# A change to a kernel

A Trainium2 kernel in raw Bass. Each change is traced through the code before it is run; then its result is given, and at the end why.

## The inputs

From the reference program:

~~~python
D_MODEL = 1024
BATCH = 1
SEQ = 256
DEPTH = 2
SSM_WIDTH = D_MODEL // 2
SSM_GROUP = 16
SSM_GROUPS = SSM_WIDTH // SSM_GROUP
SSM_STATE = 64
ATTN_WIDTH = D_MODEL - SSM_WIDTH
ATTN_HEAD_DIM = 64
ATTN_HEADS = ATTN_WIDTH // (2 * ATTN_HEAD_DIM)
IN_COLS = SSM_WIDTH + 3 * ATTN_WIDTH
D_FF = 2752
N_EXPERTS = 8
TOP_K = 2
D_FF_EXPERT = 3584
N_DENSE = (DEPTH + 1) // 2
N_MOE = DEPTH // 2
Q_BLOCK = 128
NORM_EPS = 1e-6
STEP_MIN = 1e-3
STEP_MAX = 1e-1
kernel_name = "hymba_style_s5_diffattn_moe_encoder"
~~~

The reference program's inputs, by name, type and shape:

~~~text
x: float32 [1, 256, 1024]
g_mix: float32 [2, 1024]
w_in: float32 [2, 1024, 2048]
ssm_lambda_re: float32 [2, 2, 32, 64]
ssm_lambda_im: float32 [2, 2, 32, 64]
ssm_log_step: float32 [2, 2, 32]
ssm_b_re: float32 [2, 2, 32, 64, 16]
ssm_b_im: float32 [2, 2, 32, 64, 16]
ssm_c_re: float32 [2, 2, 32, 16, 64]
ssm_c_im: float32 [2, 2, 32, 16, 64]
ssm_d: float32 [2, 512]
w_glu: float32 [2, 512, 512]
b_glu: float32 [2, 512]
g_ssm_out: float32 [2, 512]
lambda_q1: float32 [2, 64]
lambda_k1: float32 [2, 64]
lambda_q2: float32 [2, 64]
lambda_k2: float32 [2, 64]
g_subln: float32 [2, 128]
w_out: float32 [2, 1024, 1024]
g_ffn: float32 [2, 1024]
dense_w_gate: float32 [1, 1024, 2752]
dense_w_up: float32 [1, 1024, 2752]
dense_w_down: float32 [1, 2752, 1024]
w_router: float32 [1, 1024, 8]
b_router: float32 [1, 8]
moe_w_gate: float32 [1, 8, 1024, 3584]
moe_w_up: float32 [1, 8, 1024, 3584]
moe_w_down: float32 [1, 8, 3584, 1024]
g_final: float32 [1024]
~~~

## The kernel

This version passes the check below. Parts that the changes do not touch are left out, as marked.

~~~python
import math
from contextlib import ExitStack
import numpy as np
import concourse.bass as bass
from concourse import mybir
ALU = mybir.AluOpType
ACT = mybir.ActivationFunctionType
F32 = mybir.dt.float32
F32R = mybir.dt.float32r
I32 = mybir.dt.int32
U32 = mybir.dt.uint32
AX = mybir.AxisListType
P = 128
D = 1024
KT = D // P
SEQ = 256
TT = SEQ // P
DEPTH = 2
SW = 512
FT = SW // P
GROUP, STATE = 16, 64
NG = SW // GROUP
GP = NG // 2
ST = GP * 2
PAIRS = GP // 2
NCH = SEQ // 2
HEADS, HD = 4, 64
DFF, DFF_E, NE = 2752, 3584, 8
HC = 2 * P
NC_D = -(-DFF // HC)
NC_E = DFF_E // HC
PIECE = 4 * 2 * HC
RING = 6
# ... lines 34 to 37 left out
CAP = P
# ... lines 39 to 56 left out
STEPS = max(GP + 3, ATN_AT[-1] + 3)
def beside(i):
    work = []
    for k, at in enumerate(ZQKV_AT):
        if at == i:
            work.append((f"zqkv{k}", "A"))
            if k == 0:
                work += [(f"loc{d}", "D") for d in range(2)]
    for h in range(HEADS):
        at = i - HEAD_AT[h]
# ... lines 67 to 80 left out
UNITS = ([("norm", "D"), ("norm", "A")] * 2 + [("zu", "A")] * 2 + [("bt", "A")] * PAIRS
# ... lines 82 to 93 left out
LCAP = CAP // 2
# ... lines 95 to 105 left out
def unit(l, stage, k=0):
    return l * UL + FIRST[stage] + k
# ... lines 108 to 110 left out
def bank(u):
    return RING0 + u % RINGN
# ... lines 113 to 153 left out
    at, turn, filled = {}, {}, [0] * (PLACES + ONCE)
# ... lines 155 to 164 left out
before = {}
PLACED, LANDED = placed()
def encoder(nc, x, consts, rows, params, bmat, cmat, dmat, wmix, wglu, wrouter, wdense, wmoe, tokens, out):
    with ExitStack() as ctx:
# ... lines 169 to 173 left out
        ps = ctx.enter_context(nc.psum_tensor("ps", [P, 8, 512], F32))
# ... lines 175 to 185 left out
        hT = sb("hT", [P, KT, SEQ])
# ... lines 187 to 196 left out
        exact = sb("exact", [P, P + TT * SEQ], F32R)
# ... lines 198 to 224 left out
        sb("hidden_and_picks", [P, 2 * 2 * SEQ + 2 * HC + 2 * TT * CAP])
        slots = sb("slots", [P, 2, SEQ], F32R)
# ... lines 227 to 231 left out
        xh = sb("xh", [P, KT, SEQ], F32R)
        xl = sb("xl", [P, KT, SEQ], F32R)
        hidh = sb("hidh", [P, 2, SEQ], F32R)
        hidl = sb("hidl", [P, 2, SEQ], F32R)
        hv = sb("hv", [P, 2, HC])
        pick = sb("pick", [P, 2, TT, CAP])
        wT = sb("wT", [P, 2, SEQ])
# ... lines 239 to 253 left out
        bw = sb("bw", [P, PAIRS, 2, 2, P])
        cw = sb("cw", [P, 2, ST, 64])
        loc = sb("loc", [P, PAIRS, P])
        phase = sb("phase", [P, 2, SEQ])
        turns = sb("turns", [P, 2, 2, SEQ])
        trig = sb("trig", [P, 3, 3, SEQ])
        ush = sb("ush", [P, PAIRS, NCH + 1])
        usw = sb("usw", [P, PAIRS, NCH])
# ... lines 262 to 264 left out
        uT = sb("uT", [P, FT, SEQ])
        yq = uT
        qk = sb("qk", [P, 2, HEADS, SEQ])
        cyt = sb("cyt", [P, KT + 2 * FT, SEQ])
# ... lines 269 to 271 left out
        def part(at, *shape):
            names = "abcd"[:len(shape)]
            sizes = dict(zip(names, shape))
            flat = lent[:, at * SEQ:at * SEQ + math.prod(shape) * SEQ]
# ... lines 276 to 284 left out
        btmp = lent[:, 0:8 * SEQ].rearrange("p (r d k a h) -> p r d k a h", r=2, d=2, k=PAIRS, a=2)
        qT, kT = qk[:, 0], qk[:, 1]
        wg = qk[:].rearrange("p a (f b) t -> p (a f) (b t)", b=2)
        cat, yt, th = cyt[:, 0:KT], cyt[:, KT:KT + FT], cyt[:, KT + FT:KT + 2 * FT]
        bt = cyt[:].rearrange("p (k r) (d m) -> p k r d m", k=PAIRS, d=2)
        bth = cyt[:].rearrange("p (k r) (d a j h) -> p k r d a j h", k=PAIRS, d=2, a=2, j=2)
        ident = cst[:, C_ID:C_ID + P]
        ones = cst[:, C_ONE:C_ONE + P]
        identr, distr = exact[:, 0:P], exact[:, P:P + TT * SEQ]
        names = """in_x0 in_x1 in_cst in_par in_b in_c in_glu in_wr out_done unit_done emptied_act emptied_dve act_chain
            dve_chain sumsq rstd hn_ready small_act small_dve cw_ready phase_ready frac_ready trig_ready bu_ready
            bu_read bu_turned ri_ready scanned summed c_done gin gtanh g_ready gss_done gss_root qs_ready
            score_ready sums_ready diag_ready normed cat_ready hi_done lo_done piece_done silu_done
            hv_ready turned hid_hi hid_lo dense_added lg_done routed_exp ex_done gain_in sel_ready pos_done
            tagged rows_tagged tables_ready order_ready final_ready products in_d u_zero in_ush in_usw lamb_ready in_yq in_yq_last in_id
            fsumsq frstd xh_part xl_part scale_ready dense_half hn_out in_tokens in_exact
            final_gain final_sum final_mean final_root final_inverse
            picked meta_done meta_out in_rows in_light_rows gathered xh_half xl_half xlight_done
            slots_ready acc_act acc_dve scattered added
            light_done light_silu lv_ready light_turned light_hid light_half light_act light_dve
            in_hn o_picked o_gathered o_xh o_xl o_weighed o_turned o_ready o_half o_act o_dve o_scattered o_added""".split()
        s = {n: sem(n) for n in names}
# ... lines 307 to 316 left out
        class Stack:
# ... lines 318 to 332 left out
            def walk(self, eng, step):
# ... lines 334 to 338 left out
                for j in range(8):
                    step(j, 0, *order[j])
                peeled = 0 if self.moe else 1
                with eng.Fori(1, turns - peeled) as g:
                    for j in range(2, 8):
                        step(j, g, *order[j])
                for j in range(2, 8) if peeled else ():
# ... lines 346 to 351 stand in the diff
            return slice(e, e + 1) if isinstance(e, int) else bass.ds(e, 1)
        def at_least(eng, what, n):
            if not isinstance(n, int) or n > 0:
                eng.wait_ge(s[what], n)
        @block.sync
        def _(sp):
            sp.dma_start(X[:, 0], x[:, 0]).then_inc(s["in_x0"], 16)
# ... lines 359 to 371 left out
            def spread_u(l):
                sp.wait_ge(s["u_zero"], l + 1)
                sp.wait_ge(s["emptied_act"], emptied(unit(l, "zu", 1))[1])
                for q in range(4):
                    for j in range(2):
                        to = 64 * (q % 2) + 32 * j
                        sp.dma_start(ush[to:to + 32, q // 2:PAIRS:2, j:j + NCH],
                                     uT[32 * q:32 * q + 32, :, j * NCH:(j + 1) * NCH]).then_inc(s["in_ush"], 16)
                for q in range(4):
                    for j in range(2):
                        to = 64 * (q % 2) + 32 * (1 - j)
                        sp.dma_start(usw[to:to + 32, q // 2:PAIRS:2, :],
                                     uT[32 * q:32 * q + 32, :, j * NCH:(j + 1) * NCH]).then_inc(s["in_usw"], 16)
            def gather_y(l, ft):
                sp.wait_ge(s["g_ready"], FT * l + ft + 1)
                if ft == 0:
                    sp.wait_ge(s["in_ush"], 128 * (l + 1))
                    sp.wait_ge(s["in_usw"], 128 * (l + 1))
                for b in range(2):
                    for a in range(2):
                        for j in range(2):
                            at, to = 64 * a + 32 * j, 32 * (2 * b + a)
                            sp.dma_start(yq[to:to + 32, ft, j * NCH:(j + 1) * NCH],
                                         th[at:at + 32, ft, b * NCH:(b + 1) * NCH]).then_inc(s["in_yq_last" if ft == FT - 1 else "in_yq"], 16)
            def mixer(l):
                if l == 0:
                    mix(l, 0)
                sp.dma_start(cyt[:], bmat[l]).then_inc(s["in_b"], 16)
# ... lines 400 to 403 left out
                sp.dma_start(cw[:], cmat[l]).then_inc(s["in_c"], 16)
                sp.dma_start(loc[:], dmat[l]).then_inc(s["in_d"], 16)
# ... lines 406 to 416 left out
                for ft in range(1, FT - 1):
                    gather_y(l, ft)
                sp.wait_ge(s["c_done"], GP * (l + 1))
# ... lines 420 to 426 left out
                gather_y(l, FT - 1)
# ... lines 428 to 439 left out
            def over_piece(j, g, e):
                first, last = isinstance(g, int) and g == 0, isinstance(g, int) and g == 3 * NC_E // RING - 1
                block, half = ((3 * g, 1), (3 * g - 1, 1), (3 * g + 1, 0), (3 * g + 1, 1), (3 * g + 2, 0), (3 * g + 3, 0))[j]
                if first and j < 2:
# ... lines 444 to 520 left out
        def _(pool):
            pool.dma_start(identr, consts[:, C_ID:C_ID + P]).then_inc(s["in_exact"], 16)
            pool.dma_start(distr, consts[:, C_DIST:C_DIST + TT * SEQ]).then_inc(s["in_exact"], 16)
            for l in range(DEPTH):
                for i in range(GP):
                    n = GP * l + i
                    b = i % 2
                    pool.wait_ge(s["scanned"], n + 1)
                    if n >= 2:
                        pool.wait_ge(s["c_done"], n - 1)
                    nc.gpsimd.tensor_tensor(ro[:, b, 0], st[:, n % 3], trig[:, n % 3, 0:1, :].to_broadcast([P, 2, SEQ]),
# ... lines 532 to 535 left out
                    nc.gpsimd.tensor_tensor(ro[:, b, 0], ro[:, b, 0], ro[:, b, 1],
                                            ALU.add).then_inc(s["summed"], 1)
# ... lines 538 to 555 left out
        def _(act):
            chain = [0]
            def link(ins):
                chain[0] += 1
                ins.then_inc(s["act_chain"], 1)
                act.wait_ge(s["act_chain"], chain[0])
# ... lines 562 to 581 left out
            def norm_empty(l, stage, gain):
                for k in (1, 3):
                    full(unit(l, stage, k))
                    for j in range(2):
                        f = 2 * k + j
                        ins = nc.scalar.activation(hT[:, f, :], ps[:, bank(unit(l, stage, k)), j * 256:j * 256 + 256],
                                                   ACT.Copy, scale=par[:, l, gain + f:gain + f + 1])
                    ins.then_inc(s["emptied_act"], 1)
            def phases(l, i):
                n = GP * l + i
# ... lines 592 to 594 left out
                for d in range(2):
                    turn = small[:, 4, 2 * i + d:2 * i + d + 1]
                    c = slice(d * NCH, (d + 1) * NCH)
                    nc.scalar.activation(phase[:, 0, c], cst[:, C_T:C_T + NCH], ACT.Copy, scale=turn)
                    ins = nc.scalar.activation(phase[:, 1, c], cst[:, C_T:C_T + NCH], ACT.Identity, bias=col[:, 17:18],
# ... lines 600 to 602 left out
            def nearest(l, i):
                act.wait_ge(s["act_chain"], chain[0])
                if GP * l + i >= 2:
                    act.wait_ge(s["trig_ready"], GP * l + i - 1)
                nc.scalar.activation(turns[:, i % 2], phase[:], ACT.Copy, bias=ROUND).then_inc(s["phase_ready"], 1)
            def trigs(l, i, between=None):
                n = GP * l + i
# ... lines 610 to 618 left out
            def gelu_tanh(l, ft):
                act.wait_ge(s["gin"], FT * l + ft + 1)
                nc.scalar.activation(th[:, ft], th[:, ft], ACT.Tanh, scale=GELU_C).then_inc(s["gtanh"], 1)
            def attention(l, h, at):
                if at == T_EXP:
                    if h >= 2:
                        full(unit(l, f"turn{h - 2}"))
                    for m in range(2):
                        act.wait_ge(s["score_ready"], 2 * (HEADS * l + h) + m + 1)
                        pb = ps[:, bank(unit(l, f"map{h}.{m}"))]
# ... lines 629 to 694 left out
            for l in range(DEPTH):
# ... lines 696 to 759 left out
                act.wait_ge(s["c_done"], GP * (l + 1))
# ... lines 761 to 766 left out
                for k in range(2):
                    u = unit(l, "glu", k)
                    full(u)
                    for j in range(2):
                        f = 2 * k + j
                        ins = nc.scalar.activation(th[:, f], ps[:, GLU_BANKS[k], j * 256:j * 256 + 256], ACT.Tanh,
                                                   bias=col[:, 20 + f:21 + f], scale=0.25)
                    ins.then_inc(s["emptied_act"], 1)
                act.wait_ge(s["gss_done"], l + 1)
                nc.scalar.activation(col[:, 32:34], ps[:, 2, 0:TT], ACT.Sqrt, bias=col[:, 19:20],
                                     scale=1.0 / SW).then_inc(s["gss_root"], 1)
                ffn_squares(l)
                if l == 0:
                    for k in range(4):
                        u = unit(l, "fnorm", k)
                        full(u)
                        for j in range(2):
                            f = 2 * k + j
                            ins = nc.scalar.activation(xh[:, f], ps[:, bank(u), j * 256:j * 256 + 256], ACT.Copy,
# ... lines 786 to 885 left out
            def over_expert(n):
                def middle():
                    act.wait_ge(s["o_turned"], n)
                    nc.scalar.activation(wT[:, 0], ps[:, 7, 0:SEQ], ACT.Copy).then_inc(s["o_ready"], 1)
# ... lines 890 to 923 left out
        def _(dve):
            chain = [0]
            def link(ins):
                chain[0] += 1
                ins.then_inc(s["dve_chain"], 1)
                dve.wait_ge(s["dve_chain"], chain[0])
            def full(u):
                dve.wait_ge(s["unit_done"], u + 1)
            ts, tt, stt = nc.vector.tensor_scalar, nc.vector.tensor_tensor, nc.vector.scalar_tensor_tensor
# ... lines 933 to 952 left out
            def norm_empty(l, stage, gain):
                for k in (0, 2):
                    u = unit(l, stage, k)
                    full(u)
                    for j in range(2):
                        f = 2 * k + j
                        ins = ts(hT[:, f, :], ps[:, bank(u), j * 256:j * 256 + 256],
                                 par[:, l, gain + f:gain + f + 1], None, ALU.mult)
                    ins.then_inc(s["emptied_dve"], 1)
            def wrap(dst, src, tmp):
                link(ts(tmp, src, ROUND, None, ALU.add))
                link(stt(dst, tmp, ROUND, src, ALU.subtract, ALU.subtract))
            def scalars(l):
# ... lines 966 to 980 left out
                stt(sm[:, 8], sm[:, 9], ROUND, sm[:, 10], ALU.subtract, ALU.subtract).then_inc(s["small_dve"], 1)
# ... lines 982 to 1014 left out
            def turn_b(l):
# ... lines 1016 to 1018 left out
                def lam(r, d):
                    return (small[:, r].rearrange("p (k a d h) -> p k a d h", a=2, d=2, h=1)[:, :, :, d, :]
                            .to_broadcast([P, PAIRS, 2, 32]))
# ... lines 1022 to 1033 left out
            def fold_c(l):
                def f(k):
                    return fold[:, k].rearrange("p (t a) -> p t a", a=1).to_broadcast([P, 2 * ST, 32])
                c = [cw[:, r].rearrange("p i (j n) -> p (i j) n", j=2) for r in range(2)]
                dve.wait_ge(s["lamb_ready"], l + 1)
                dve.wait_ge(s["in_c"], 16 * (l + 1))
                tt(ctmp[:, 0], c[0], f(1), ALU.mult)
                link(tt(ctmp[:, 1], c[1], f(1), ALU.mult))
                tt(c[0], c[0], f(0), ALU.mult)
                link(tt(c[1], c[1], f(0), ALU.mult))
                tt(c[0], c[0], ctmp[:, 1], ALU.subtract)
                stt(c[1], c[1], -1.0, ctmp[:, 0], ALU.mult, ALU.subtract).then_inc(s["cw_ready"], 1)
# ... lines 1046 to 1059 stand in the diff
                dve.wait_ge(s["phase_ready"], n + 1)
                stt(turns[:, i % 2], turns[:, i % 2], ROUND, phase[:], ALU.subtract,
# ... lines 1062 to 1090 stand in the diff
                dve.wait_ge(s["ri_ready"], n + 1)
                if n >= 3:
                    dve.wait_ge(s["products"], n - 2)
                for d in range(2):
                    decay = small[:, 16, 2 * i + d:2 * i + d + 1].to_broadcast([P, NCH])
# ... lines 1096 to 1102 stand in the diff
                full(u)
                c, least = 64 + 4 * (h % 2) + 2 * m, col[:, 34 + 2 * m:36 + 2 * m]
                at_least(dve, "score_ready", 2 * (HEADS * l + h) + m - 1)
                link(nc.vector.tensor_reduce(least, ps[:, bank(u)].rearrange("p (a t) -> p a t", a=TT), axis=AX.X, op=ALU.min))
                ts(col[:, c:c + 2], least, SLOPES[h], None, ALU.mult).then_inc(s["score_ready"], 1)
            def sums(l, h):
                c = 4 * (h % 2)
# ... lines 1110 to 1112 left out
            def head_norm(l, b):
                dve.wait_ge(s["emptied_act"], emptied(unit(l, f"oms{b}"))[1])
                heads = cat[:, FT + 2 * b:FT + 2 * b + 2]
                link(nc.vector.reciprocal(osq[:, b], osq[:, b]))
                tt(heads, heads, osq[:, b], ALU.mult).then_inc(s["normed"], 1)
            def attention_out(l, b, at):
                for k in range(2 * at, 2 * at + 2):
# ... lines 1120 to 1124 left out
                    tt(xs, xs, ps[:, bank(u)], ALU.add).then_inc(s["emptied_dve"], 1)
# ... lines 1126 to 1129 left out
            def stream(stack, nt, more, hooks=None, middle=None):
# ... lines 1131 to 1135 left out
                def step(j, g, kind, c):
# ... lines 1137 to 1144 left out
                    if kind == "B":
# ... lines 1146 to 1149 left out
                        else:
                            for t in range(nt):
                                ins = stt(hv[:, t], ps[:, t, HC:2 * HC], col[:, 6 + t:7 + t], hv[:, t], ALU.mult, ALU.mult)
# ... lines 1153 to 1160 left out
            for l in range(DEPTH):
# ... lines 1162 to 1168 left out
                nc.vector.memset(ush[:, :, 0:NCH + 1:NCH], 0.0).then_inc(s["u_zero"], 1)
# ... lines 1170 to 1181 left out
                for i in range(STEPS):
# ... lines 1183 to 1192 left out
                    if i < GP:
# ... lines 1194 to 1196 left out
                    if i + 2 < GP:
                        fracs(l, i + 2)
                    if i == LOCAL_AT + 1:
                        local(l)
# ... lines 1201 to 1209 left out
                    if i % 4 == 1 and 1 < i < GP + 2:
                        gelu_in(l, i // 4 - 1)
                    if i % 4 == 2 and 2 < i < GP + 3:
                        gelu_out(l, i // 4 - 1)
                for k in range(2):
                    dve.wait_ge(s["emptied_act"], emptied(unit(l, "glu", k))[1])
                    f = slice(2 * k, 2 * k + 2)
                    link(stt(yt[:, f], th[:, f], 1.0, yq[:, f], ALU.add, ALU.mult))
                    for f in range(2 * k, 2 * k + 2):
                        ins = ts(cat[:, f], yt[:, f], par[:, l, Q_GSSM + f:Q_GSSM + f + 1], None, ALU.mult)
                    ins.then_inc(s["cat_ready"], 1)
                    f = slice(2 * k, 2 * k + 2)
                    ins = tt(th[:, f], yt[:, f], yt[:, f], ALU.mult)
                ins.then_inc(s["qs_ready"], 1)
                dve.wait_ge(s["gss_root"], l + 1)
                link(nc.vector.reciprocal(col[:, 92:94], col[:, 32:34]))
                for k in range(4):
# ... lines 1227 to 1230 left out
                    stt(xs, ps[:, bank(u)], col[:, 92 + t:93 + t], xs, ALU.mult, ALU.add).then_inc(s["emptied_dve"], 1)
                if l:
                    norm_empty(l, "fnorm", Q_GFFN)
                else:
                    for k in range(4):
                        u = unit(l, "fnorm", k)
                        dve.wait_ge(s["xh_part"], k + 1)
                        for j in range(2):
                            f = 2 * k + j
                            ins = stt(xl[:, f], ps[:, bank(u), j * 256:j * 256 + 256],
# ... lines 1241 to 1258 left out
            for t in range(TT):
                stt(hn[:, t], X[:, t], col[:, 6 + t:7 + t], gain_row[:], ALU.mult, ALU.mult).then_inc(s["hn_out"], 1)
# ... lines 1261 to 1274 left out
            for t in range(TT):
                ins = stt(lg[:, t], lgp[:, t], col[:, 6 + t:7 + t], br, ALU.mult, ALU.add)
            link(ins)
            largest(50, oh0)
            link(stt(lg, oh0, -3.0e38, lg, ALU.mult, ALU.add))
# ... lines 1280 to 1291 left out
            link(stt(rt[:, 6], pos, 1.0, sel, ALU.add, ALU.mult))
            link(ts(rt[:, 6], rt[:, 6], -1.0, None, ALU.add))
            def full_experts():
# ... lines 1295 to 1305 left out
                link(stt(col[0:1, 58:59], col[0:1, 58:59], 16.0, col[0:1, 57:58], ALU.mult, ALU.add))
                link(stt(col[0:1, 59:60], col[0:1, 59:60], 256.0, col[0:1, 58:59], ALU.mult, ALU.add))
# ... lines 1308 to 1314 left out
            def rank_experts():
                load = ps[:, 7, TT * NE:TT * NE + NE]
                link(stt(rank[:, 0], load, 8.0, numbers, ALU.mult, ALU.subtract))
# ... lines 1318 to 1351 left out
            def find(n):
# ... lines 1353 to 1356 left out
                for t in range(TT):
                    pos = ranked[:, 0, t, k:k + 1]
                    if light:
                        slot = cst[:, C_T:C_T + LCAP].rearrange("p (a t) -> p a t", a=1).to_broadcast([P, 2, LCAP])
                        to = pick[:, light, t].rearrange("p (a t) -> p a t", a=2)
                    else:
                        slot, to = cst[:, C_T:C_T + CAP], pick[:, light, t]
                    ins = ts(to, slot, pos, None, ALU.is_equal)
# ... lines 1365 to 1381 left out
            def gather_half(m, r):
                dve.wait_ge(s["xh_half"], 2 * m + r + 1)
                b = 4 + r if m == 0 else 7
                to = xheavy[m % 2]
                tt(to[:, 1, 4 * r:4 * r + 4], ps[:, b].rearrange("p (a t) -> p a t", a=4),
                   to[:, 0, 4 * r:4 * r + 4].bitcast(F32), ALU.subtract).then_inc(s["xl_half"], 1)
# ... lines 1388 to 1397 left out
            def evict(m):
                for k in range(2):
                    at = slice(k * 512, (k + 1) * 512)
                    dve.wait_ge(s["acc_act"], 2 * m + k + 1)
                    stt(heavy_lo[:, at], ps[:, 2 + k], slot_tag[:, m % 2, 0, 2:3], heavy_hi[:, at].bitcast(F32),
                        ALU.mult, ALU.subtract).then_inc(s["acc_dve"], 1)
            def evict_light(m):
                for k in range(2):
                    at = slice(k * 512, (k + 1) * 512)
                    dve.wait_ge(s["light_act"], 2 * m + k + 1)
                    stt(light_lo[:, at], ps[:, 4 + k], slot_tag[:, m % 2, 1, 2:3], light_hi[:, at].bitcast(F32),
# ... lines 1409 to 1495 left out
            def final_scale(m):
                for t in range(TT):
# ... lines 1498 to 1504 left out
                    stt(outs[t], X[:, t], col[:, 6 + t:7 + t], gain_row[:], ALU.mult, ALU.mult).then_inc(s["final_ready"], 1)
# ... lines 1506 to 1527 left out
        def _(pe):
            mm = nc.tensor.matmul
# ... lines 1530 to 1540 left out
            def turn_tokens(l, stage, rows, t):
                for k in range(4):
# ... lines 1543 to 1545 left out
                    for j in range(2):
                        f = 2 * k + j
                        ins = nc.tensor.transpose(ps[:, bank(u), j * 256 + t * P:j * 256 + (t + 1) * P],
# ... lines 1549 to 1554 left out
            def project(l, u, c, k):
                free(u)
                for j in range(2):
                    n = 2 * k + j
                    for f in range(KT):
                        ins = mm(ps[:, bank(u), j * 256:j * 256 + 256], mixw[:, c % 2, f, n * P:(n + 1) * P],
# ... lines 1561 to 1563 left out
            def turn_b(l):
                pe.wait_ge(s["lamb_ready"], l + 1)
                for k in range(PAIRS):
                    u = unit(l, "bt", k)
                    free(u)
                    for r in range(2):
                        for d in range(2):
# ... lines 1571 to 1595 stand in the diff
                n = GP * l + i
                k = i // 2
# ... lines 1598 to 1604 stand in the diff
                        for b in range(2):
                            q = 64 * b
# ... lines 1607 to 1613 stand in the diff
            def scores(l, h):
                if h == 0:
                    empty_wait(unit(l, "zqkv3"))
                    pe.wait_ge(s["in_exact"], 32)
                to = []
                for m in range(2):
                    u = unit(l, f"map{h}.{m}")
                    free(u)
                    to.append([ps[:, bank(u), q * 256:q * 256 + 256] for q in range(TT)])
                    for q in range(TT):
                        mm(to[m][q], identr, distr[:, q * SEQ:(q + 1) * SEQ], start=(q == 0), stop=False)
                for q in range(TT):
                    for m in range(2):
                        r = slice(HD * m, HD * m + HD)
                        ins = mm(to[m][q], qT[r, h, q * P:(q + 1) * P], kT[r, h, :], start=False, stop=(q == TT - 1))
                        if q == TT - 1:
                            ins.then_inc(s["unit_done"], 1)
            def attention(l, stage):
                u, h = unit(l, stage), int(stage.split(".")[0][-1])
                free(u)
                if stage[:4] == "turn":
                    pe.wait_ge(s["diag_ready"], HEADS * l + h + 1)
                    for kt in range(TT):
                        for q in range(TT):
                            at = kt * 256 + q * P
                            for m in range(2):
                                ins = mm(ps[:, bank(u), at:at + P], S[:, h % 2, m, q, kt * P:(kt + 1) * P], diag[:, m, q],
                                         start=(m == 0), stop=(m == 1))
                elif stage[:4] == "head":
                    empty_wait(unit(l, "zqkv5"))
                    empty_wait(unit(l, f"turn{h}"))
                    for kt in range(TT):
                        ins = mm(ps[:, bank(u), 0:SEQ], v[:, kt, h * P:(h + 1) * P], AT[:, kt],
                                 start=(kt == 0), stop=(kt == TT - 1))
                elif stage[:3] == "oms":
                    empty_wait(unit(l, f"head{2 * h + 1}"))
                    ins = mm(ps[:, bank(u)], ones, osq[:, h], start=True, stop=True)
                else:
# ... lines 1652 to 1656 left out
                    for a in range(2):
                        f = FT + 2 * h + a
                        ins = mm(ps[:, bank(u), :], cat[:, f, t * P:(t + 1) * P], mixw[:, c % 2, f, :],
                                 start=(a == 0), stop=(a == 1))
                ins.then_inc(s["unit_done"], 1)
            def glu(l, k, fs):
                if fs[0] == 0:
                    pe.wait_ge(s["scanned"], GP * (l + 1))
                for f in fs:
                    for j in range(2):
                        n = 2 * k + j
                        ins = mm(ps[:, GLU_BANKS[k], j * 256:j * 256 + 256], wg[:, f, n * P:(n + 1) * P], yq[:, f],
                                 start=(f == 0 and j == 0), stop=(f == FT - 1 and j == 1))
                if fs[-1] == FT - 1:
                    ins.then_inc(s["unit_done"], 1)
            def output(l, k, fs):
# ... lines 1673 to 1676 left out
                for f in fs:
                    ins = mm(ps[:, bank(u), :], cat[:, f, t * P:(t + 1) * P], mixw[:, c % 2, f, :],
                             start=(f == 0), stop=(f == FT - 1))
                if fs[-1] == FT - 1:
                    ins.then_inc(s["unit_done"], 1)
            def zqkv(l, k):
# ... lines 1683 to 1687 left out
                else:
                    free(u)
                    t = k - 4
                    for f in range(KT):
                        ins = mm(ps[:, bank(u), :], hT[:, f, t * P:(t + 1) * P], mixw[:, chunk(l, 3) % 2, f, :],
                                 start=(f == 0), stop=(f == KT - 1))
                    ins.then_inc(s["unit_done"], 1)
            def stream(stack, nt, after_d0=None, middle=None, before_b0=None, by_columns=False):
# ... lines 1696 to 1709 left out
                def step(j, g, kind, c):
# ... lines 1711 to 1718 left out
                    if kind == "D" and by_columns and j == 3 * stack.n - 1:
                        pe.wait_ge(s["hid_lo"], k + 1)
                        for n in range(2):
                            for a in range(2):
                                for i, (x2, w2) in enumerate(((hidh, wh), (hidl, wh), (hidh, wl))):
                                    at = a * D + n * 512
                                    ins = mm(ps[:, 2 + n], x2[:, a, 0:P], w2[slot][:, at:at + 512], start=False,
# ... lines 1726 to 1728 left out
                    if kind == "D":
                        pe.wait_ge(s["hid_lo"], k + 1)
                        first, last = j == 4 and isinstance(g, int) and g == 0, j == 3 * stack.n - 1
# ... lines 1732 to 1734 left out
                        for a, t in order:
                            for i, (x2, w2) in enumerate(((hidh, wh), (hidl, wh), (hidh, wl))):
                                for n in range(2):
                                    at = a * D + n * 512
                                    rows = slice(0, used(P, c, g) if a else P)
                                    ins = mm(ps[:, 2 + 2 * t + n], x2[rows, a, t * P:(t + 1) * P],
                                             w2[slot][rows, at:at + 512], start=first and a == 0 and i == 0, stop=last and a == 1 and i == 2)
# ... lines 1742 to 1744 left out
                        if first and after_d0:
# ... lines 1746 to 1749 left out
                    for t in range(nt):
                        b = t if nt == TT else c % 2
                        for f in range(4):
# ... lines 1753 to 1755 left out
                            for i, (x2, w2) in enumerate(halves):
                                to, of = ps[:, b], w2[slot][:, f * 512:(f + 1) * 512]
                                if used(HC, c, g) < HC:
                                    to, of = gate_up(to, used(HC, c, g)), gate_up(of, used(HC, c, g))
                                ins = mm(to, x2[:, fx, t * P:(t + 1) * P], of,
# ... lines 1761 to 1765 left out
            for l in range(DEPTH):
                if l == 0:
                    pe.wait_ge(s["in_id"], 16)
                norm(l)
                ht_ready(l, "norm")
                mix_wait(pe, chunk(l, 0))
                for k in range(2):
# ... lines 1773 to 1788 stand in the diff
                        elif stage[:3] == "map":
                            if stage[-1] == "0":
                                scores(l, int(stage[3]))
                        elif stage != "glu":
                            attention(l, stage)
                    if i == GLU_END:
                        pe.wait_ge(s["in_yq_last"], 128 * (l + 1))
                        for k in range(2):
                            glu(l, k, range(FT - 1, FT))
# ... lines 1798 to 1800 left out
                    if 0 < i <= GP and i % 2 == 0:
                        outputs(l, i - 2)
                    if i == GLU_AT:
                        pe.wait_ge(s["in_glu"], 16 * (l + 1))
                        pe.wait_ge(s["in_yq"], 128 * (FT - 1) * (l + 1))
                        glu(l, 0, range(FT - 1))
                        glu(l, 1, range(FT - 1))
                pe.wait_ge(s["cat_ready"], 2 * l + 1)
                for k in range(4):
                    output(l, k, range(FT // 2))
                pe.wait_ge(s["qs_ready"], l + 1)
                for t in range(TT):
                    for f in range(FT):
                        ins = mm(ps[:, 2, t:t + 1], th[:, f, t * P:(t + 1) * P], ones[:, 0:1], start=(f == 0),
                                 stop=(f == FT - 1))
                ins.then_inc(s["gss_done"], 1)
                for k in range(4):
                    output(l, k, range(FT // 2, FT))
# ... lines 1819 to 1824 left out
            for f in range(KT):
                if f % 2 == 0:
                    empty_wait(unit(DEPTH - 1, "fnorm", f // 2))
                for t in range(TT):
                    ins = mm(ps[:, 0, t * NE:(t + 1) * NE], hT[:, f, t * P:(t + 1) * P], wr[:, f, :],
# ... lines 1830 to 1833 left out
            mm(ps[:, 6, 0:NE], tri, rt[:, 4, 0], start=True, stop=True)
            mm(ps[:, 6, NE:2 * NE], ones, rt[:, 4, 0], start=True, stop=False)
            mm(ps[:, 6, NE:2 * NE], tri, rt[:, 4, 1], start=False, stop=True).then_inc(s["pos_done"], 1)
            mm(ps[:, 7, 2 * NE:3 * NE], ones, rt[:, 4, 0], start=True, stop=False)
            mm(ps[:, 7, 2 * NE:3 * NE], ones, rt[:, 4, 1], start=False, stop=True).then_inc(s["pos_done"], 1)
            def heavy(letter, c):
# ... lines 1840 to 1843 left out
                if letter == "D":
# ... lines 1845 to 1847 left out
                    for a in range(2):
                        for i, (x2, w2) in enumerate(((hidh, wh), (hidl, wh), (hidh, wl))):
                            for n in range(2):
                                at = a * D + n * 512
                                ins = mm(ps[:, 2 + n], x2[:, a, 0:P], w2[:, at:at + 512],
# ... lines 1853 to 1862 left out
                for f in range(4):
                    fx = f + (4 if letter == "B" else 0)
                    for i, (k, w2) in enumerate(((0, wh), (1, wh), (0, wl))):
                        ins = mm(ps[:, gate_bank(c)], xheavy[m % 2][:, k, fx], w2[:, f * 512:(f + 1) * 512],
                                 start=(fx == 0 and i == 0), stop=(fx == KT - 1 and i == 2))
                ins.then_inc(s["piece_done"], 1)
            def light(letter, c):
# ... lines 1870 to 1873 left out
                if letter == "D":
# ... lines 1875 to 1877 left out
                    for n in range(2):
                        for q in range(2):
                            at = q * D + n * 512
                            ins = mm(ps[LCAP * q:LCAP * q + LCAP, 4 + n], lhid[:, q], part[:, at:at + 512], start=(x == 0),
                                     stop=(x == NC_E - 1), tile_position=(0, LCAP * q))
# ... lines 1883 to 1893 left out
                for f in range(4):
                    fx = f + (4 if letter == "B" else 0)
                    of = part[:, f * 512:(f + 1) * 512].rearrange("p (a n) -> p a n", a=2)
                    for q in range(2):
                        to = ps[LCAP * q:LCAP * q + LCAP, 1, 0:SEQ].rearrange("p (a n) -> p a n", a=2)
                        ins = mm(to, xlight[:, m % 2, fx], of[:, :, q * P:(q + 1) * P], start=(fx == 0),
                                 stop=(fx == KT - 1), tile_position=(0, LCAP * q))
# ... lines 1901 to 1909 left out
            def meta(n):
# ... lines 1911 to 1919 left out
                for t in range(TT):
                    ins = mm(ps[:, 7, 0:3], pick[:, light, t], tags[:, light, t], start=(t == 0), stop=(t == TT - 1))
# ... lines 1922 to 1939 left out
            def gather_first_light():
                pe.wait_ge(s["picked"], 2)
                for f in range(KT):
                    for t in range(TT):
                        ins = mm(ps[:, 7, f * LCAP:(f + 1) * LCAP], hn[:, t, f * P:(f + 1) * P], pick[:, 1, t, 0:LCAP],
                                 start=(t == 0), stop=(t == TT - 1))
                ins.then_inc(s["gathered"], 1)
            def spread(to, of_light, t, k, first, last):
                at = slice(k * 512, (k + 1) * 512)
                for i, part in enumerate((light_hi, light_lo) if of_light else (heavy_hi, heavy_lo)):
                    ins = mm(to, slots[:, of_light, t * P:(t + 1) * P], part[:, at], start=first and i == 0,
# ... lines 1951 to 2015 left out
            def over_expert(n):
# ... lines 2017 to 2023 left out
                for f in range(KT):
                    for t in range(TT):
                        ins = mm(ps[:, 4 + f // 4, (f % 4) * P:(f % 4 + 1) * P], hn[:, t, f * P:(f + 1) * P],
# ... lines 2027 to 2032 left out
                for k in range(2 * TT):
# ... lines 2034 to 2038 left out
                    mm(ps[:, SCATTER[k]], wT[:, 0, t * P:(t + 1) * P], ybuf[:, j * 512:(j + 1) * 512],
                       start=True, stop=True).then_inc(s["o_scattered"], 1)
            pe.wait_ge(s["picked"], 1)
            for f in range(KT):
                for t in range(TT):
                    ins = mm(ps[:, 4 + f // 4, (f % 4) * P:(f % 4 + 1) * P], hn[:, t, f * P:(f + 1) * P],
# ... lines 2045 to 2072 left out
def kernel(**inputs):
# ... lines 2074 to 2143 left out
    got = run_bass_kernel_spmd(nc, [arrays], core_ids=[0]).results[0]["y_out"]
    return np.ascontiguousarray(got).reshape(1, SEQ, D)
~~~

## The check

Each version is built for the chip and then run in the instruction-level simulator with its race detector on. The run must end, and the outputs must be finite and agree with the reference within bounds. A version can fail by a data race, a semaphore race, a deadlock, NaN or inf, wrong values, a read of memory that it has not written, or a refusal by the build. The simulator fills memory that was never written with NaN and refuses most reads of bytes that still belong to an earlier tile.

## Change 1, to the kernel above

~~~diff
--- before.py
+++ after.py
@@ -346,6 +346,20 @@
                     step(j, turns - 1, *order[j])
                 for j in range(2 + 6 * turns, 3 * self.n):
                     step(j, 0, *order[j])
+        def scan_bank(n):
+            return n % 3
+        def y_bank(ft):
+            return ps[:, 3, ft % 2 * SEQ:ft % 2 * SEQ + SEQ]
+        def own_b(k, r):
+            at = cyt[:].rearrange("p f t -> p (f t)")
+            first = (2 * k + r) * 2 * P
+            if k < PAIRS - 1 or r == 0:
+                blocks = at[:, first:first + 10 * 32].rearrange("p (d b h) -> p b d h", d=2, h=32)
+                return blocks[:, 0:3:2]
+            blocks = at[:, first - 2 * 32:first + 8 * 32].rearrange("p (d b h) -> p b d h", d=2, h=32)
+            return blocks[:, 2:5:2]
+        def own_c(k, r):
+            return cw[:, r, 4 * k:4 * k + 4].rearrange("p (a d) (j n) -> p a (d j) n", a=2, j=2)[:, :, 0:4:3, :]
         def gate_bank(c):
             return 1 if c == 1 else 0
         def one(e):
@@ -1046,14 +1060,16 @@
                 dve.wait_ge(s["cw_ready"], l + 1)
             def local(l):
                 dve.wait_ge(s["in_d"], 16 * (l + 1))
-                for d in range(2):
-                    u = unit(l, f"loc{d}")
+                for b in range(2):
+                    u = unit(l, f"loc{b}")
                     full(u)
-                    for a in range(2):
-                        at, to = 64 * a + 32 * d, 64 * a + 32 * (1 - d)
-                        blk = loc[at:at + 32, :, to:to + 32]
-                        got = ps[at:at + 32, bank(u)].rearrange("p (k a n) -> p k a n", a=2, n=32)[:, :, a, :]
-                        ins = tt(blk, blk, got, ALU.add)
+                    pairs = slice(b * PAIRS // 2, (b + 1) * PAIRS // 2)
+                    for d in range(2):
+                        for a in range(2):
+                            at, to = 64 * a + 32 * d, 64 * a + 32 * (1 - d)
+                            blk = loc[at:at + 32, pairs, to:to + 32]
+                            got = ps[at:at + 32, bank(u)].rearrange("p (k a d n) -> p k a d n", a=2, d=2, n=32)[:, :, a, d, :]
+                            ins = tt(blk, blk, got, ALU.add)
                     ins.then_inc(s["emptied_dve"], 1)
             def fracs(l, i):
                 n = GP * l + i
@@ -1062,29 +1078,28 @@
                         ALU.subtract).then_inc(s["frac_ready"], 1)
             def gelu_in(l, ft):
                 dve.wait_ge(s["c_done"], GP * l + 4 * (ft + 1))
-                y = ps[:, 2 + ft % 2, 0:SEQ]
+                y = y_bank(ft)
                 link(nc.vector.tensor_copy(yt[:, ft], y))
                 link(tt(th[:, ft], yt[:, ft], y, ALU.mult))
                 link(ts(th[:, ft], th[:, ft], 0.044715, 1.0, ALU.mult, ALU.add))
                 tt(th[:, ft], th[:, ft], y, ALU.mult).then_inc(s["gin"], 1)
             def gelu_out(l, ft):
                 dve.wait_ge(s["gtanh"], FT * l + ft + 1)
-                stt(th[:, ft], th[:, ft], 1.0, ps[:, 2 + ft % 2, 0:SEQ], ALU.add, ALU.mult).then_inc(s["g_ready"], 1)
+                stt(th[:, ft], th[:, ft], 1.0, y_bank(ft), ALU.add, ALU.mult).then_inc(s["g_ready"], 1)
             def rotate_in(l, i):
                 n = GP * l + i
-                b = i % 2
                 dve.wait_ge(s["trig_ready"], n + 1)
                 dve.wait_ge(s["bu_ready"], n + 1)
                 if n:
                     dve.wait_ge(s["ri_ready"], n)
-                bu = ps[:, b].rearrange("p (r t) -> p r t", r=2)
+                bu = ps[:, scan_bank(n)].rearrange("p (r t) -> p r t", r=2)
                 tt(ri2[:], bu[:, ::-1, :], trig[:, n % 3, 1:3, :], ALU.mult).then_inc(s["bu_read"], 1)
                 dve.wait_ge(s["bu_read"], n + 1)
                 tt(bu, bu, trig[:, n % 3, 0:1, :].to_broadcast([P, 2, SEQ]), ALU.mult).then_inc(s["bu_turned"], 1)
             def add_in(l, i):
                 n = GP * l + i
                 dve.wait_ge(s["bu_turned"], n + 1)
-                bu = ps[:, i % 2].rearrange("p (r t) -> p r t", r=2)
+                bu = ps[:, scan_bank(n)].rearrange("p (r t) -> p r t", r=2)
                 tt(bu, bu, ri2[:], ALU.add).then_inc(s["ri_ready"], 1)
             def scan(l, i):
                 n = GP * l + i
@@ -1096,7 +1111,7 @@
                     for r in range(2):
                         c = r * SEQ + d * NCH
                         ins = nc.vector.tensor_tensor_scan(st[:, n % 3, r, d * NCH:(d + 1) * NCH], decay,
-                                                           ps[:, i % 2, c:c + NCH], 0.0, ALU.mult, ALU.add)
+                                                           ps[:, scan_bank(n), c:c + NCH], 0.0, ALU.mult, ALU.add)
                 ins.then_inc(s["scanned"], 1)
             def score(l, h, m):
                 u = unit(l, f"map{h}.{m}")
@@ -1571,25 +1586,27 @@
                             at = (2 * r + d) * P
                             ins = nc.tensor.transpose(ps[:, bank(u), at:at + P], bt[:, k, r, d], ident)
                     ins.then_inc(s["unit_done"], 1)
-            def bu(l, i):
+            def bu_pair(l, i):
                 n = GP * l + i
-                if n >= 2:
+                if n > 2:
                     pe.wait_ge(s["scanned"], n - 1)
-                k, q = i // 2, 64 * (i % 2)
+                k = i // 2
                 for d in range(2):
-                    u = ush[q:q + 64, k, NCH:0:-1] if d else ush[q:q + 64, k, 0:NCH]
                     for r in range(2):
                         c = r * SEQ + d * NCH
-                        ins = mm(ps[:, i % 2, c:c + NCH], bw[q:q + 64, k, r, d, :], u, start=True, stop=True,
-                                 tile_position=(q, 0))
-                ins.then_inc(s["bu_ready"], 1)
-            def local(l, d):
-                u = unit(l, f"loc{d}")
+                        for b in range(2):
+                            q = 64 * b
+                            u = ush[q:q + 64, k, NCH:0:-1] if d else ush[q:q + 64, k, 0:NCH]
+                            ins = mm(ps[:, scan_bank(n + b), c:c + NCH], bw[q:q + 64, k, r, d, :], u, start=True, stop=True,
+                                     tile_position=(q, 0))
+                            if d == 1 and r == 1:
+                                ins.then_inc(s["bu_ready"], 1)
+            def local(l, b):
+                u = unit(l, f"loc{b}")
                 free(u)
-                c = cw[:].rearrange("p r (k a d) (j n) -> p r k a d j n", a=2, d=2, j=2)
-                for k in range(PAIRS):
+                for k in range(PAIRS // 2):
                     for r in range(2):
-                        ins = mm(ps[:, bank(u), k * 64:k * 64 + 64], bt[:, k, r, d], c[:, r, k, :, d, d, :],
+                        ins = mm(ps[:, bank(u), k * P:k * P + P], own_b(b * PAIRS // 2 + k, r), own_c(b * PAIRS // 2 + k, r),
                                  start=(r == 0), stop=(r == 1))
                 ins.then_inc(s["unit_done"], 1)
             def outputs(l, i):
@@ -1598,7 +1615,7 @@
                 ft, c = k // 2, k % 2 * NCH
                 if i % 4 == 0 and FT * l + ft >= 2:
                     pe.wait_ge(s["g_ready"], FT * l + ft - 1)
-                mm(ps[:, 2 + ft % 2, c:c + NCH], loc[:, k, :], usw[:, k, :], start=True, stop=False)
+                mm(y_bank(ft)[:, c:c + NCH], loc[:, k, :], usw[:, k, :], start=True, stop=False)
                 pe.wait_ge(s["summed"], n + 2)
                 for d in range(2):
                     for r in range(2):
@@ -1607,7 +1624,7 @@
                             a = ro[:, b, 0, r, d * NCH:(d + 1) * NCH]
                             if d:
                                 a = a[:, ::-1]
-                            ins = mm(ps[q:q + 64, 2 + ft % 2, c:c + NCH], cw[:, r, 2 * (i + b) + d, :], a, start=False,
+                            ins = mm(y_bank(ft)[q:q + 64, c:c + NCH], cw[:, r, 2 * (i + b) + d, :], a, start=False,
                                      stop=(d == 1 and r == 1), tile_position=(0, q))
                             if d == 1 and r == 1:
                                 ins.then_inc(s["c_done"], 1)
@@ -1773,16 +1790,15 @@
                     project(l, unit(l, "zu", k), chunk(l, 0), k)
                 turn_b(l)
                 for i in range(STEPS):
-                    if 0 < i < GP - 1:
-                        bu(l, i + 1)
+                    if i % 2 and i < GP - 1:
+                        bu_pair(l, i + 1)
                     for stage, _ in beside(i):
                         if stage[:4] == "zqkv":
                             zqkv(l, int(stage[4:]))
                             if stage == "zqkv0":
                                 empty_wait(unit(l, "bt", PAIRS - 1))
                                 pe.wait_ge(s["in_ush"], 128 * (l + 1))
-                                bu(l, 0)
-                                bu(l, 1)
+                                bu_pair(l, 0)
                         elif stage[:3] == "loc":
                             pe.wait_ge(s["cw_ready"], l + 1)
                             local(l, int(stage[3:]))
~~~

### Trace

1. The hunks in order.
 - Helpers: `scan_bank(n)` = n % 3 (PSUM banks 0, 1, 2), `y_bank(ft)` (halves of bank 3), `own_b` (cyt), `own_c` (cw).
 - DVE `local`: loops over pair halves b; touches `loc`, ring units loc0/loc1, `emptied_dve`.
 - DVE `gelu_in`, `gelu_out`: y moves from bank 2 + ft % 2 to a half of bank 3.
 - DVE `rotate_in`, `add_in`, `scan`: bank i % 2 becomes n % 3.
 - PE `bu` becomes `bu_pair`: two groups per call, `scanned` wait under `if n > 2`, `bu_ready` twice.
 - PE `local`: four pairs per unit, 128 columns each.
 - PE `outputs`: writes go to `y_bank(ft)`.
 - PE loop: `bu_pair(l, i + 1)` at odd i < GP - 1; `bu_pair(l, 0)` beside zqkv0.

2. Constants: NG = 32, GP = 16, ST = 32, PAIRS = 8, NCH = 128, SEQ = 256, FT = 4. cyt has 16 * 256 = 4096 columns.

3. Does `own_b` select the right columns? For k = 0, r = 0, columns 0:320 split as d = 2 (step 160), b = 5 (step 32), h = 32. Taking b = 0, 2 gives starts 0, 160, 64, 224. In `bth` order, d * 128 + a * 64 + j * 32, those are (d0,a0,j0), (d1,a0,j1), (d0,a1,j0), (d1,a1,j1), so j = d throughout. The output partition is 64a + 32d + h. For k = 7, r = 1, first = 3840: the slice is 3776:4096, and b = 2, 4 start at 3840 and 3904, with d adding 160. The same choice results, within bounds. The largest first of the other branch is 14 * 256 = 3584, ending at 3904.

4. Does `own_c` match? States 4k..4k+3 split as (a d), columns as (j n). The merged (d j) has uniform step 32, and 0:4:3 picks (0,0) and (1,1). Its 2 * 2 * 32 = 128 columns are ordered a, d, n. The stationary operand also has 128 columns in three free dims. The Trainium skill describes an operand as a start address with step/count pairs in a 4-D layout, which has room for this. Both read SBUF.

5. DVE `local` reads rows 64a + 32d from `(k a d n)` with [:, :, a, d, :], k = 4: 4 * 2 * 2 * 32 = 512, one bank. Row block (a,d) meets column block (a,d), which is the product that the old code took from the d unit. `slice(b * 8 // 2, ...)` gives 0:4 and 4:8, matching `own_b(b * PAIRS // 2 + k, r)`. One `emptied_dve` per unit remains. Each k group closes before the next start, so clearing bits across the bank loses no partial sum. This part closes.

6. `bu_pair` for the general case: n even writes banks n % 3 and (n + 1) % 3, last used by groups n - 3 and n - 2. Group n - 2 is released by `scanned` >= n - 1. At i = 5, n = 6 writes banks 0 and 1, old users 3 and 4; the wait is for 5, so scans 0..4 are done. At i = 13, n = 14 writes banks 2 and 0, old users 11 and 12; the wait is for 13. For l = 1, n = 16 waits for 15 and writes banks 1 and 2, users 13 and 14. These hold.

7. First trips in layer 0. `bu_pair(0, 0)` writes n = 0 into bank 0 and n = 1 into bank 1, with no previous scan. Then `bu_pair(0, 2)` at i = 1 has n = 2. It writes n = 2 into bank 2, and n + 1 = 3 into `scan_bank(3)` = 0. Bank 0 still belongs to group 0. Is there a wait? `if n > 2:` is false at n = 2, so `pe.wait_ge(s["scanned"], n - 1)`, which would have been for 1, is skipped. The removed `bu` had `if n >= 2` and took that wait for its n = 2.

8. What does DVE do in bank 0 meanwhile? `rotate_in(0, 0)` waits `bu_ready` >= 1, reads the bank into `ri2`, multiplies in place; `add_in` adds in place; `scan` reads `ps[:, scan_bank(n), c:c + NCH]` and raises `scanned`. All of it needs group 0's values. PE's next printed instruction at step 1 is `bu_pair(l, i + 1)`, whose q = 64 matmuls with `start=True` overwrite the very same columns. The printed lines between are loc work. `free(u)` waits concern ring units, and its body is left out; nothing printed makes those releases follow scan(0). DVE's `local` runs only at LOCAL_AT + 1, and PE issues loc units without waiting for its result. So the write and the DVE accesses are unordered.

9. Second place: y. `outputs(0, 4)` at step 6 has ft = 1, writes bank 3 columns 256:384 with the `loc` matmul. Its guard `FT * l + ft >= 2` is false, and `summed` is waited only after that matmul. DVE's `gelu_in(0)` (end of step 5) and `gelu_out(0)` (step 6) read bank 3 columns 0:256 then. For ft = 2 the wait is `g_ready` >= 1, which leaves ft = 1's reads of the other half unordered. The Trainium skill says that a TensorE write beside a VectorE access of one bank and quadrant collides even at disjoint columns. The old banks 2 and 3 kept these apart. This is a bank conflict unless hidden waits in `beside` happen to order it.

10. Progress: odd step i waits for i scans, whose groups 0..i-1 were already issued, and `outputs` waits for groups already issued. `bu_ready` rises once per group, in order. No cycle shows.

11. Ranking: the missing wait at n = 2 comes first, at step 1 of layer 0, with overlapping bytes in bank 0; the shared bank 3 follows at step 6. Wrong values could result from either, but a race detector would report the unordered access earlier. The forecast is a data race.

Verdict before the run: it fails with a data race (chance of passing: 6 in 100).

### Result

The version was refused by the build.

~~~text
AssertionError: matmul: the stationary operand (lhsT) lowers to [[4096, 128], [64, 2], [160, 2], [1, 32]], which must be a [K, M] pattern with exactly one free dimension (got 4 dims including the partition dim); slice or rearrange lhsT so its free dims merge (the compiler back end: "RHS AP can only have one free dimension")
  line 2159, in kernel: encoder(nc, *aps, tokens, out)
  line 1542, in encoder: @block.tensor
  line 1804, in _: local(l, int(stage[3:]))
  line 1609, in local: ins = mm(ps[:, bank(u), k * P:k * P + P], own_b(b * PAIRS // 2 + k, r), own_c(b * PAIRS // 2 + k, r),
~~~

## Trying a fix

The message refuses the stationary operand of PE `local`. Its `[4096, 128]` is the partition dim; `[64, 2]`, `[160, 2]`, `[1, 32]` are `own_b`'s b, d and h. The wanted starts 0, 64, 160, 224 have gaps of 64, 96, 64, so the three cannot merge. Step 4 allowed three free dims, but a stationary operand has one. A repair must supply contiguous weights: `bt[:, k, r, d]` has 128 columns, and each direction gets its own 64 output columns, ordered k, d, a, n. Both loc units keep their pair halves, and no staging copy is needed. DVE must read d before a. No other printed stationary operand has this shape. Separately, the guard `n > 2` from step 7 is mended, as group 3 overwrites bank 0.

~~~diff
--- before.py
+++ after.py
@@ -351,14 +351,4 @@
         def y_bank(ft):
             return ps[:, 3, ft % 2 * SEQ:ft % 2 * SEQ + SEQ]
-        def own_b(k, r):
-            at = cyt[:].rearrange("p f t -> p (f t)")
-            first = (2 * k + r) * 2 * P
-            if k < PAIRS - 1 or r == 0:
-                blocks = at[:, first:first + 10 * 32].rearrange("p (d b h) -> p b d h", d=2, h=32)
-                return blocks[:, 0:3:2]
-            blocks = at[:, first - 2 * 32:first + 8 * 32].rearrange("p (d b h) -> p b d h", d=2, h=32)
-            return blocks[:, 2:5:2]
-        def own_c(k, r):
-            return cw[:, r, 4 * k:4 * k + 4].rearrange("p (a d) (j n) -> p a (d j) n", a=2, j=2)[:, :, 0:4:3, :]
         def gate_bank(c):
             return 1 if c == 1 else 0
@@ -1069,5 +1059,5 @@
                             at, to = 64 * a + 32 * d, 64 * a + 32 * (1 - d)
                             blk = loc[at:at + 32, pairs, to:to + 32]
-                            got = ps[at:at + 32, bank(u)].rearrange("p (k a d n) -> p k a d n", a=2, d=2, n=32)[:, :, a, d, :]
+                            got = ps[at:at + 32, bank(u)].rearrange("p (k d a n) -> p k d a n", a=2, d=2, n=32)[:, :, d, a, :]
                             ins = tt(blk, blk, got, ALU.add)
                     ins.then_inc(s["emptied_dve"], 1)
@@ -1589,5 +1579,5 @@
             def bu_pair(l, i):
                 n = GP * l + i
-                if n > 2:
+                if n >= 2:
                     pe.wait_ge(s["scanned"], n - 1)
                 k = i // 2
@@ -1605,8 +1595,12 @@
                 u = unit(l, f"loc{b}")
                 free(u)
+                c = cw[:].rearrange("p r (k a d) (j n) -> p r k a d j n", a=2, d=2, j=2)
                 for k in range(PAIRS // 2):
-                    for r in range(2):
-                        ins = mm(ps[:, bank(u), k * P:k * P + P], own_b(b * PAIRS // 2 + k, r), own_c(b * PAIRS // 2 + k, r),
-                                 start=(r == 0), stop=(r == 1))
+                    pair = b * PAIRS // 2 + k
+                    for d in range(2):
+                        at = k * P + d * 64
+                        for r in range(2):
+                            ins = mm(ps[:, bank(u), at:at + 64], bt[:, pair, r, d], c[:, r, pair, :, d, d, :],
+                                     start=(r == 0), stop=(r == 1))
                 ins.then_inc(s["unit_done"], 1)
             def outputs(l, i):
~~~

The operands return to the forms that built before, and four pairs times two directions times 64 columns fill one bank of 512. Each r group closes before the next start. The wait for one scan is reachable, since group 0 is issued at step 0. The main risk is bank 3: PE writes one y half while DVE may read the other, which a bank-level check would refuse; a byte-level one would not. Chance of passing: 66 in 100.

The patched version failed with a data race.

~~~text
PsumBankConflict: PSUM bank conflict (core 0): PE WRITE(ps) and the earlier DVE READ(ps) both use PSUM bank 3, partitions 0-31, and nothing orders them: the earlier instruction is DVE instruction #129 and engine PE is only synchronized with DVE instructions through #117. Two engines may not access one 2048-byte PSUM bank within the same 32-partition quadrant at the same time, reads included and whether or not their bytes overlap (here partitions 0-127 on DVE and 0-127 on PE): the bank is one single-ported RAM per partition and the hardware does not arbitrate. On trn2 the NEFF runs to completion and NRT reports TRAINIUM_NC_ERROR_TYPE_PSUM_COLLISION (NRT_EXEC_COMPLETED_WITH_ERR, code 1004), a colliding read can return corrupted data and a colliding Activation or DVE write is mostly dropped; measured for every pairing of a PE write, an Activation read or write and a DVE read or write in one block, clean across quadrants and across banks. Order the two with a semaphore wait, or put them on different banks. (neuron-cc's scheduler fences such pairs, in a pass concourse does not run; Tile s
~~~

### A second try, on top of the first

The build now gets past the stationary operand, so the first fault is gone and another that it hid shows: the bank 3 conflict of step 9. DVE instruction #129 reads `ps` in bank 3; PE's wait reaches DVE only through #117. The only printed DVE reads of bank 3 during the scan steps are `gelu_in` and `gelu_out`. `outputs(0, 4)` has FT * l + ft = 1, so its guard, `>= 2`, skips the wait, and later ft waits are one count short. That spacing suited banks 2 and 3 in turn; `y_bank` put both halves in bank 3. A repair can hold each new ft until `gelu_out` of the previous one, g_ready >= FT * l + ft. Waiting in `outputs` keeps the single y bank; splitting the halves would undo it. The message is cut after "Tile s".

~~~diff
--- before.py
+++ after.py
@@ -1608,6 +1608,6 @@
                 k = i // 2
                 ft, c = k // 2, k % 2 * NCH
-                if i % 4 == 0 and FT * l + ft >= 2:
-                    pe.wait_ge(s["g_ready"], FT * l + ft - 1)
+                if i % 4 == 0 and FT * l + ft >= 1:
+                    pe.wait_ge(s["g_ready"], FT * l + ft)
                 mm(y_bank(ft)[:, c:c + NCH], loc[:, k, :], usw[:, k, :], start=True, stop=False)
                 pe.wait_ge(s["summed"], n + 2)
~~~

The last DVE read of an ft raises g_ready, so every read precedes the next ft's matmuls; layer 1 starts at 4. At step 6 PE waits for `gelu_out(0)`, which DVE reaches in its step 6 using groups up to 6, issued at step 5, and ring units issued before `outputs`. The wait should therefore end. The risk is a deadlock through left-out Activation steps, or a conflict in another reused bank. Chance of passing: 80 in 100.

The patched version passed the check.

The run confirms that the patched version builds and passes without the refusal or the bank conflict; it was not run on a chip. The first try's "must supply contiguous weights" was stricter than the message, which asks for one free dimension; one uniform step larger than 1 is also one dimension. It gives up packing both directions into one `local` matmul and overlapping PE's next y half with DVE's GELU reads. Reading `yt`, which `gelu_in` already fills, could release the bank earlier. The `n >= 2` guard was not tested alone. That the new wait ends was argued partly from left-out lines.

## Why change 1 failed

The message states the rule: a stationary operand has exactly one free dimension. Before the change, `bt[:, k, r, d]` supplied 128 adjacent columns with both j blocks. The moving view selected its blocks by d, and DVE's read at rows `64 * a + 32 * d` kept only the output rows with j = d.

For bank 3, the Trainium skill's PSUM page gives the rule: two engines need an order per bank and quadrant, even at disjoint columns. Before, consecutive ft alternated banks, so the wait for `gelu_out` of ft - 2 was enough.

On a chip. The build refuses this version, so no program exists and nothing reaches a chip.

The trace in hindsight. Step 4 went wrong. It counted three free dims in the stationary operand and closed on the claim that a 4-D layout "has room for this". That general encoding was taken as the limit for lhsT, without the matmul's own narrower rule. Step 3 had already found the starts 0, 160, 64, 224. Even when sorted they are not evenly spaced, so the printed helper alone shows that no single free dim exists.

Step 11 ranked the races first, but the assertion is raised while the program is being built, before any simulation.

Step 9 was right about the shared bank 3: with the build fault gone, the first try's run reported that conflict, so no left-out wait ordered it. The n = 2 overwrite of steps 7 and 8 is well supported by the printed lines, but no run showed it, because the first try restored its wait before any simulation.

To carry over. When a change gives a matmul a new lhsT view, reduce its access pattern to merged step/count pairs and require a single free dimension; where it does not merge, one repair is to split the matmul over whole slices that do, and to let the reader select the output rows. When a change puts two alternating buffers into one PSUM bank, recount every wait that was spaced for two banks.
